# A change to a kernel

A Trainium2 kernel in raw Bass. Each change is traced through the code before it is run; then its result is given, and at the end why.

## The inputs

From the reference program:

~~~python
D_MODEL = 1024
BATCH = 1
SEQ = 1024
DEPTH = 1
CHUNK = 64
D_MIX = D_MODEL
SB_HEADS = 8
SB_HEAD_DIM = 64
D_SB = SB_HEADS * SB_HEAD_DIM
CONV_GROUPS = 8
D_CONV = D_MIX - D_SB
CONV_WIDTH = 3
Q_BLOCK = 128
D_IN_PROJ = 3 * D_SB + 3 * D_CONV
PEER_HEADS = 8
N_KEYS = 128
N_EXPERTS = N_KEYS * N_KEYS
D_KEY = 256
D_HALF = D_KEY // 2
TOPK_HALF = 16
TOPK = 16
TOKEN_BLOCK = 128
EPS = 1e-6
kernel_name = "hymba_stickbreak_shortconv_peer_block"
_drawn_inputs = setup_inputs
def setup_inputs(seed: int = 0) -> dict:
    key = jax.random.key(seed)
    ks = jax.random.split(key, 16)
    f32 = jnp.float32
    def gain(k, n):
        return (1.0 + 0.02 * jax.random.normal(k, (DEPTH, n))).astype(f32)
    return {
        "x": jax.random.normal(ks[0], (BATCH, SEQ, D_MODEL), f32),
        "norm1_g": gain(ks[1], D_MODEL),
        "w_in": jax.random.normal(ks[2], (DEPTH, D_MODEL, D_IN_PROJ), f32) * D_MODEL ** -0.5,
        "q_norm_g": gain(ks[3], SB_HEAD_DIM),
        "k_norm_g": gain(ks[4], SB_HEAD_DIM),
        "conv_w": jax.random.normal(ks[5], (DEPTH, CONV_WIDTH, D_CONV), f32) * CONV_WIDTH ** -0.5,
        "sb_out_g": gain(ks[6], D_SB),
        "conv_out_g": gain(ks[7], D_CONV),
        "w_out": jax.random.normal(ks[8], (DEPTH, D_MIX, D_MODEL), f32) * D_MIX ** -0.5,
        "norm2_g": gain(ks[9], D_MODEL),
        "peer_w_q": jax.random.normal(ks[10], (DEPTH, D_MODEL, PEER_HEADS * D_KEY), f32) * D_MODEL ** -0.5,
        "peer_sub_keys": jax.random.normal(ks[11], (DEPTH, 2, N_KEYS, D_HALF), f32) * D_HALF ** -0.5,
        "peer_u": jax.random.normal(ks[12], (DEPTH, N_EXPERTS, D_MODEL), f32) * D_MODEL ** -0.5,
        "peer_v": jax.random.normal(ks[13], (DEPTH, N_EXPERTS, D_MODEL), f32) * 0.5,
    }
def setup_inputs(seed=0):
    import zlib
    import numpy as np
    out = dict(_drawn_inputs(seed))
    spreads = {}
    factors = {'q_norm_g': 11.161,
     'k_norm_g': 15.521,
     'conv_out_g': 2.81,
     'sb_out_g': 5.178,
     'norm2_g': 3.55}
    for name, (base, spread) in spreads.items():
        noise = np.random.default_rng([zlib.crc32(name.encode()), seed]).standard_normal(out[name].shape)
        drawn = base * np.exp(spread * noise) if base else spread * noise
        out[name] = __import__('jax').numpy.asarray(drawn.astype(out[name].dtype))
    for name, factor in factors.items():
        out[name] = (out[name] * factor).astype(out[name].dtype)
    return out
~~~

## The kernel

This version passes the check below. Parts that the changes do not touch are left out, as marked.

~~~python
from contextlib import ExitStack
import concourse.bass as bass
from concourse import mybir
F32 = mybir.dt.float32
U32 = mybir.dt.uint32
I32 = mybir.dt.int32
ALU = mybir.AluOpType
ACT = mybir.ActivationFunctionType
AX_X = mybir.AxisListType.X
P = 128
D = 1024
S = 1024
BLOCKS = S // P
KD = D // P
HEADS = 8
DH = 64
DSB = HEADS * DH
CH = DSB // P
SCALE = DH ** -0.5
PH = 8
TOPK = 16
NKEYS = 128
PICKS = PH * TOPK
HALF = P // 2
PAIRS = PICKS // 2
QUARTERS = 4
QPICKS = PICKS // QUARTERS
SLOTS = 8
U_HOLD, V_HOLD = 5, SLOTS
TURN = U_HOLD + V_HOLD
CELLS = TURN + 1
W_SLOTS = 3
X_SLOTS = 3
H_SLOTS = 2
G_SLOTS = 4
S_SLOTS = 7
MIX_LAG = 3
PIECES = 48
HELD = 11
EARLY = 32
SPARE = 5
TURN_OVER = SPARE + W_SLOTS
X_AT = (28, 30)
SPARE_END = 4 * TURN_OVER - W_SLOTS
FIRST_HELD = PIECES - HELD
FIRST_ROOM = FIRST_HELD - 6
LOAD_FROM = 8
WARM = 22
EPS = 1e-6
MASKED = -1e30
TAKEN = -3e38
MAGIC = float(0x5F3759DF)
SUPER = (1, 1, 2, 2, 2)
FIRST = [sum(SUPER[:f]) for f in range(len(SUPER))]
REST_BEGIN = 3
WHEN = [(-1, -1, 16), (8, 66, 84), (72, 224, 262), (262, 470, 514), (521, 732, 775)]
RANK_TIME = [0, 2, 4, 7, 9, 11, 14, 15, 17, 20, 25]
RANK_LEAD = 34
RANK_BEGIN = 2
STORE_LATER, LOAD_LATER = 6, 10
X_LATE = 4
H2_AT = {3: 266, 5: 518, 7: 790}
PIECE_K, PIECE_V, PIECE_CONV, PIECE_OUT, PIECE_PEER = 4, 8, 12, 24, 32
EARLY_PICKS, FIRST_GATES, FIRST_PICKS = PIECE_PEER + 5, PIECE_PEER + 8, PIECE_PEER + 10
SOON = TOPK // 2
C_G1, C_CONV, C_GCV, C_GSB, C_GQ, C_GK, C_G2, C_END = 0, 8, 20, 24, 28, 29, 30, 38
def super_of(b):
    return max(f for f in range(len(SUPER)) if FIRST[f] <= b)
def heads_at_once(b):
    return max(1, min(HEADS, S // (P * (b + 1)) // 2 * 2))
def passes(b):
    return HEADS // heads_at_once(b)
PASS0 = [sum(passes(b) for b in range(b0)) for b0 in range(BLOCKS + 1)]
def cell(t):
    return -t * pow(U_HOLD, -1, TURN) % TURN
def home(f, j):
    if j >= FIRST_HELD:
        return "held", j - FIRST_HELD
    if f == 0:
        return ("early", j % CELLS) if j < EARLY else ("stream", 0)
    if f == 1 and j < SPARE_END and j % TURN_OVER < SPARE:
        return "spare", j % TURN_OVER
    if j >= FIRST_ROOM:
        kind, room = divmod(j - FIRST_ROOM, 3)
        if f <= room + 1:
            return ("vals", "keys")[kind], room + 1
    return "stream", 0
STREAM = [(f, j) for f in range(len(SUPER)) for j in range(PIECES) if home(f, j)[0] == "stream"]
PLACED = ([(0, j) for j in range(FIRST_HELD, PIECES)] + [(1, j) for j in range(SPARE)]
          + [(1, j) for j in range(FIRST_ROOM, FIRST_HELD)])
def piece_at(n, j):
    if n == 2 and PIECE_OUT <= j < PIECE_PEER:
        return PIECE_OUT + (0, 1, 4, 5, 2, 3, 6, 7)[j - PIECE_OUT]
    return j
def front_steps(f):
    n, blocks = SUPER[f], range(FIRST[f], FIRST[f] + SUPER[f])
    piece = (2.8, 2.0)[n - 1] * n
    def w(*pieces):
        if n == 1:
            return [(piece, ("w", j)) for j in pieces]
        return [(piece / 2, (half, j)) for j in pieces for half in ("v", "w")]
    def pause(ticks):
        return 0.0, ("pause", ticks)
    main = [(1.0, ("norm", blocks[0]))]
    for b in blocks[1:]:
        main += [pause(X_LATE if b >= X_SLOTS + 2 else 0), (1.0, ("norm", b))]
    main += [pause(1), (6.0, ("root1", blocks[0])), pause(6)]
    main += [(2.0, ("h_scale", b)) for b in blocks] + [pause(2)]
    main += [(3.0, ("h", b)) for b in blocks] + [(3.0, ("hT", b)) for b in blocks] + [pause(4)]
    main += w(*range(PIECE_V)) + [(1.0, ("qk_square", b)) for b in blocks] + w(8)
    main += [(6.0, ("qk_root", blocks[0]))] + w(9, 10) + [(3.0, ("qk_scale", b)) for b in blocks] + w(11)
    conv = []
    for c in range(CH):
        j = PIECE_CONV + 3 * c
        if n == 2 and c == 0:
            conv += w(j, j + 1) + [(3.0, ("qk_turn", blocks[0]))] + w(j + 2)
            conv += [(2.0 * n, ("conv", c)), (3.0, ("qk_turn", blocks[1]))]
        else:
            conv += w(*range(j, j + 3)) + [(2.0 * n, ("conv", c))]
    turns = [(b, p) for b in blocks for p in range(passes(b))]
    if n == 1:
        main += [pause(2), (3.0, ("qk_turn", blocks[0]))]
        attend = []
        for b, p in turns:
            attend += [(4.0, ("scores", b, p)), (6.0, ("stick", b, p)), (3.0, ("turn", b, p)),
                       (2.0, ("values", b, p))]
        attend += [(2.0, ("sb_turn", blocks[0])), (1.0, ("sb_sum", blocks[0])), (4.0, ("root2", blocks[0]))]
        main += conv[:3] + attend[:1] + conv[3:5] + attend[1:2] + conv[5:] + attend[2:3] + [(2.0, ("conv_sum",))]
        rest = attend[3:]
        a = 6 if f else 4
        main += rest[:-a]
        main += w(24) if f == 0 else []
        for step, j in zip(rest[-a:], range(25 if f == 0 else 24, 28)):
            main += [step] + w(j)
        main += rest[len(rest) - a + (4 if f else 3):]
        main += [(1.5, ("add", 1, 0)), (1.5, ("add", 1, 1))]
        main += w(*range(28, 32)) + [(1.5, ("add", 0, 0)), (1.5, ("add", 0, 1))]
    else:
        main += conv[:-3] + [(4.0, ("scores", *turns[0]))] + conv[-3:]
        for s in range(len(turns) + 3):
            if s >= 3:
                b, p = turns[s - 3]
                main += [(2.0, ("values", b, p))]
            if 2 <= s < len(turns) + 2:
                main += [(3.0, ("turn", *turns[s - 2]))]
            if s >= 3 and p == passes(b) - 1:
                main += [(2.0, ("sb_turn", b))]
            if 0 < s < len(turns):
                main += [(4.0, ("scores", *turns[s]))]
            if 1 <= s < len(turns) + 1:
                main += [(6.0, ("stick", *turns[s - 1]))]
            if s == 1:
                main += [(2.0, ("conv_sum",))]
            if s >= 3 and p == passes(b) - 1:
                main += [(1.0, ("sb_sum", b))]
        main += [(4.0, ("root2", blocks[0]))]
        for half in range(2):
            for part in (1, 0):
                j = 24 + 4 * half + 2 * (1 - part)
                main += w(j, j + 1) + [(1.5 * n, ("add", part, half))]
    main += [pause(2 if n == 2 else 0)] + [(4.0, ("x_turn", b)) for b in blocks]
    main += [(2.0 if n == 2 else 0.0, ("g2", blocks[0]))] if f else []
    main += [(1.0, ("h2_square", b)) for b in blocks]
    main += [(4.0, ("h2_root", blocks[0])), (2.0, ("h2", blocks[0]))]
    main += [(0.0, ("h2_copy", blocks[0]))] if f else []
    lag, peers = (1 if f == 0 else 2), []
    for j in range(PIECES - PIECE_PEER + lag):
        if j < PIECES - PIECE_PEER:
            peers += w(PIECE_PEER + j)
        if f == 0 and j % 4 == 0 and j:
            peers.insert(len(peers) - 1, (0.5, ("part", j - lag)))
            peers.insert(len(peers) - 1, (1.0, ("key_scores", j // 4 - 1)))
        elif f == 0 and j == 2:
            peers.insert(len(peers) - 1, (0.5, ("part", j - lag)))
            peers.insert(len(peers) - 1, (0.0, ("key_scores_half",)))
        elif j >= lag:
            peers += [(0.5, ("part", j - lag))]
            if (j - lag) % 4 == 3:
                peers += [(1.0, ("key_scores", (j - lag) // 4))]
    if f:
        split = 1 + max(k for k, (_, step) in enumerate(peers) if step == ("key_scores", 0))
        return main + peers[:split], peers[split:]
    place = {step: 1 + k for k, (_, step) in enumerate(peers)}
    head, e, g, z = (place[step] for step in (("key_scores", 0), ("w", EARLY_PICKS), ("w", FIRST_GATES), ("w", FIRST_PICKS)))
    once = [(1.0, (name, *part)) for name, *part in (
        ("first_rank", 0), ("first_rank", 1), ("first_turn",), ("later_rank",), ("later_sums",), ("gate", 0, 0), ("later_look",),
        ("turn_picks", 0, 0))]
    return (main + peers[:head] + [(0.0, ("h2_copy", 0))] + once[:2] + peers[head:e] + once[2:5] + peers[e:g] + once[5:6]
            + peers[g:z] + once[6:]), peers[z:]
def rank_steps(b, q):
    names = [("rank", 0), ("rank", 1), ("rank", 2), ("combine", 0), ("combine", 1), ("combine", 2), ("gate",),
             ("look_up", 0), ("look_up", 1), ("look_up", 2), ("turn_picks",)]
    return [(1.0, (name, b, q, *part)) for name, *part in names]
VECTOR_RANK = {"rank": 1.9, "combine": 1.9, "look_up": 1.8}
VECTOR_SPARE = 1.2
def vector_load(out):
    busy, over = {}, 0.0
    for tick in range(BLOCKS * PICKS):
        for f, name, *args in out.get(tick, ()):
            n = SUPER[f]
            if name == "stick":
                over += 3.6 * heads_at_once(args[0]) * P * (args[0] + 1) / S
            over += {"root1": 2.4, "hT": 1.4, "qk_root": 2.4 + 1.3 * n, "qk_scale": 1.3, "conv": 1.3 + 0.7 * n, "sb_turn": 0.7,
                     "root2": 2.4, "add": 0.8 * n, "x_turn": 1.4, "h2_root": 2.4, "h2": 2.6}.get(name, 0.0)
        busy[tick] = over
        over = max(0.0, over - VECTOR_SPARE)
    return busy
def timetable():
    out = {}
    for f in range(len(SUPER)):
        a, middle, z = WHEN[f]
        for steps, lo, hi in zip(front_steps(f), (a, middle if f else REST_BEGIN), (middle, z)):
            pauses = sum(step[1] for _, step in steps if step[0] == "pause") if hi > lo else 0
            total, so_far, paused = sum(length for length, _ in steps), 0.0, 0
            for length, step in steps:
                if step[0] == "pause":
                    paused += step[1] if hi > lo else 0
                    continue
                out.setdefault(lo + paused + int((hi - lo - pauses) * so_far / total), []).append((f, *step))
                so_far += length
    for b, tick in H2_AT.items():
        out.setdefault(tick, []).extend([(super_of(b), name, b) for name in ("g2", "h2", "h2_copy")])
    busy = vector_load(out)
    for r in range(1, BLOCKS * QUARTERS):
        before = -2
        b, q = divmod(r, QUARTERS)
        for (_, step), k in zip(rank_steps(b, q), RANK_TIME):
            start = QPICKS * r - RANK_LEAD
            tick = start + k if start >= 0 else RANK_BEGIN + k * (QPICKS * r - 10 - RANK_BEGIN) // RANK_TIME[-1]
            if step[0] in VECTOR_RANK and start >= 0:
                soon = max(before + 1, tick)
                tick = min(range(soon, soon + 4), key=lambda at: (round(busy.get(at, 0.0), 1), at))
                busy[tick] = busy.get(tick, 0.0) + VECTOR_RANK[step[0]]
            before = tick = max(before, tick)
            out.setdefault(tick, []).append((super_of(b), *step))
    return out
STEPS = timetable()
TICKS = BLOCKS * PICKS
END = TICKS + 2 + MIX_LAG
def scored(b, q):
    f = super_of(b)
    return 4 * FIRST[f] + q * SUPER[f] + (b - FIRST[f]) + 1
def nth(b, q):
    return QUARTERS * b + q + 1
def score_slot(b, q):
    return 3 + q if b % 2 else q % 3
def score_slot_before(b, q):
    if b % 2:
        return nth(b - 2, q) if b > 1 else 0
    if q == 3:
        return nth(b, 0)
    return nth(b - 2, 3 if q == 0 else q) if b else 0
def build(nc, x, wstream, chan, keys, table, out):
    with ExitStack() as ctx:
        def sb(name, shape, dt=F32):
            return ctx.enter_context(nc.sbuf_tensor(name, shape, dt))
        def ps(name, shape):
            return ctx.enter_context(nc.psum_tensor(name, shape, F32))
        def sem(name):
            return ctx.enter_context(nc.semaphore(name))
        ring = sb("ring", [P, CELLS, D])
        w_ring = sb("w_ring", [P, W_SLOTS, 1024])
        w_held = sb("w_held", [P, HELD, 1024])
        kT = sb("kT", [P, CH, S])
        vals_sb = sb("vals_sb", [P, BLOCKS, DSB])
        xs = sb("xs", [P, X_SLOTS, D])
        h2r = sb("h2r", [P, H_SLOTS, 2, D])
        hT = sb("hT", [P, KD, 2 * P])
        rb = sb("rb", [P, S])
        rc = sb("rc", [P, S])
        rd = sb("rd", [P, S])
        qT = sb("qT", [P, 2, CH, P])
        cvT = sb("cvT", [P, CH, 2 * P])
        carry = sb("carry", [P, CH, 2])
        idx_t = sb("idx_t", [P, QUARTERS, 2, TOPK], U32)
        gate_t = sb("gate_t", [P, QUARTERS, 2, TOPK])
        scores = sb("scores", [P, S_SLOTS, 512])
        gmask = sb("gmask", [P, G_SLOTS, HALF])
        wmask = sb("wmask", [P, SLOTS, HALF])
        stack = sb("stack", [P, HALF])
        ident = sb("ident", [P, P])
        band = sb("band", [P, P])
        keysT = sb("keysT", [P, 2 * NKEYS])
        ones = sb("ones", [P, 1])
        chan_sb = sb("chan_sb", [P, C_END])
        iota_f = sb("iota_f", [P, TOPK])
        top_v = sb("top_v", [P, 4, TOPK])
        top_i = sb("top_i", [P, 4, TOPK], U32)
        top_f = top_i[:].bitcast(F32)
        sum_v = sb("sum_v", [P, 2, TOPK])
        sum_p = sb("sum_p", [P, 2, TOPK], U32)
        pos = sb("pos", [P, 2, 2, TOPK], U32)
        pos_f = sb("pos_f", [P, 4 * TOPK])
        sel = pos_f[:].rearrange("p (h i k) -> p h i k", h=2, i=2)
        iota_i = pos_f[:, 0:TOPK].bitcast(I32)
        turn_src = sb("turn_src", [P, 2, 2 * TOPK])
        den = sb("den", [P, 2])
        rden = sb("rden", [P, 2])
        ss = sb("ss", [P, 4 * HEADS])
        rs_a = sb("rs_a", [P, 4 * HEADS])
        rs_t = sb("rs_t", [P, 4 * HEADS])
        ss1 = sb("ss1", [P, 2])
        inv1 = sb("inv1", [P, 2])
        invqk = sb("invqk", [P, 4 * HEADS])
        ss2 = sb("ss2", [P, 4])
        inv2 = sb("inv2", [P, 4])
        ssh = sb("ssh", [P, 2])
        invh = sb("invh", [P, 2])
        dots = sb("dots", [P, SLOTS])
        sb_sq = scores[:, 1, :]
        squares = rd
        pq = rd
        turned_over = hT[:].rearrange("p k t -> p (k t)")
        spare = (turned_over[:, 0:S], turned_over[:, S:2 * S])
        acc = ps("acc", [P, D])
        pz = ps("pz", [P, S])
        pt = ps("pt", [P, S])
        po = ps("po", [P, 512])
        small = ps("small", [P, 512])
        pick_cols, sum_cols = small[:, 0:64], small[:, 64:66]
        bank_a, bank_b, bank_c, bank_d = pz[:, 0:512], pz[:, 512:1024], pt[:, 0:512], pt[:, 512:1024]
        chan_in = sem("chan_in")
        consts_in = sem("consts_in")
        cleared = sem("cleared")
        ident_set = sem("ident_set")
        ones_set = sem("ones_set")
        band_set = sem("band_set")
        stack_set = sem("stack_set")
        iota_set = sem("iota_set")
        x_in = [sem(f"x_in{i}") for i in range(2)]
        w_in = [sem(f"w_in{i}") for i in range(W_SLOTS)]
        early_in = [sem(f"early_in{i}") for i in range(CELLS)]
        held_in = sem("held_in")
        spare_in = [sem(f"spare_in{i}") for i in range(SPARE)]
        room_in = sem("room_in")
        piece_done = sem("piece_done")
        x_squared = sem("x_squared")
        norm1 = sem("norm1")
        h_ready = sem("h_ready")
        h_turned = sem("h_turned")
        hT_ready = sem("hT_ready")
        q_kept = sem("q_kept")
        k_kept = sem("k_kept")
        v_kept = sem("v_kept")
        qk_sq = sem("qk_sq")
        qk_summed = sem("qk_summed")
        qk_norm = sem("qk_norm")
        qk_turned = sem("qk_turned")
        qkT_ready = sem("qkT_ready")
        xc_kept = sem("xc_kept")
        u_ready = sem("u_ready")
        cv_ready = sem("cv_ready")
        cvT_ready = sem("cvT_ready")
        cv_ss = sem("cv_ss")
        z_psum = sem("z_psum")
        beta_ready = sem("beta_ready")
        a_ready = sem("a_ready")
        a_turned = sem("a_turned")
        aT_ready = sem("aT_ready")
        av_done = sem("av_done")
        sb_squared = sem("sb_squared")
        sb_summed = sem("sb_summed")
        sbT_ready = sem("sbT_ready")
        added = sem("added")
        x_turned = sem("x_turned")
        h2T_ready = sem("h2T_ready")
        h2_squared = sem("h2_squared")
        invh_ready = sem("invh_ready")
        pq_ready = sem("pq_ready")
        s_part = sem("s_part")
        s_ready = sem("s_ready")
        s_half = sem("s_half")
        idx_ready = sem("idx_ready")
        idx_turned = sem("idx_turned")
        idx_kept = sem("idx_kept")
        soon_ready = sem("soon_ready")
        soon_turned = sem("soon_turned")
        soon_kept = sem("soon_kept")
        gate_kept = sem("gate_kept")
        sum_kept = sem("sum_kept")
        gate_arg = sem("gate_arg")
        gate_exp = sem("gate_exp")
        h2_ready = sem("h2_ready")
        h2_copied = sem("h2_copied")
        uv_in = [sem(f"uv_in{i}") for i in range(SLOTS)]
        dots_done = sem("dots_done")
        gmask_ready = sem("gmask_ready")
        gelu_done = sem("gelu_done")
        wmask_ready = sem("wmask_ready")
        pair_done = sem("pair_done")
        acc_free = sem("acc_free")
        x_free = sem("x_free")
        half_summed = sem("half_summed")
        last_half = sem("last_half")
        g2_set = sem("g2_set")
        y_out = [sem(f"y_out{i}") for i in range(2)]
        own_v = sem("own_v")
        def wait(eng, s, value):
            if value > 0:
                eng.wait_ge(s, value)
        def grid(ap, n):
            return ap.rearrange("p (a b) -> p a b", a=n)
        def spread(ap, n):
            return ap.unsqueeze(2).to_broadcast([ap.shape[0], ap.shape[1], n])
        def heads_of(b, p):
            m, n = heads_at_once(b), P * (b + 1)
            return [(h, 0 if m == 1 else (h % 2) * 512 + (h % m) // 2 * n) for h in range(p * m, (p + 1) * m)]
        def weights(f, j):
            kind, at = home(f, j)
            if kind == "keys":
                return kT[:, :, 2 * P * at:2 * P * (at + 1)]
            if kind == "vals":
                return vals_sb[:, 2 * at:2 * at + 2, :].rearrange("p t d -> p (t d)")
            if kind == "held":
                return w_held[:, at, :]
            if kind == "early":
                return ring[:, at, :]
            if kind == "spare":
                return (xs[:, 2, :], h2r[:, 1, 0, :], h2r[:, 1, 1, :],
                    scores[:, 3:5, :].rearrange("p s d -> p (s d)"), scores[:, 5:7, :].rearrange("p s d -> p (s d)"))[at]
            return w_ring[:, STREAM.index((f, j)) % W_SLOTS, :]
        def conv_banks(n, c):
            return (po[:], bank_a, bank_b) if n == 2 and c % 2 == 0 else (po[:], bank_c, bank_d)
        def conv_room(n):
            flat = (qT[:, 1, :, :].rearrange("p c t -> p (c t)"), scores[:, 1:3, :].rearrange("p s d -> p (s d)"))[n - 1]
            wide = n * P
            return flat[:, 0:wide], flat[:, wide:2 * wide], flat[:, 2 * wide:3 * wide + 2]
        def sticks(b, p):
            f = super_of(b)
            return (rb, rc) if SUPER[f] == 1 or (PASS0[b] + p - PASS0[FIRST[f]]) % 2 == 0 else spare
        def span(ap, b):
            m, n = heads_at_once(b), P * (b + 1)
            return ap[:, 0:n] if m == 1 else grid(ap[:], 2)[:, :, 0:m // 2 * n]
        def by_head(ap, b, lo, hi):
            m, n = heads_at_once(b), P * (b + 1)
            if m == 1:
                return ap[:, lo:n + hi]
            return grid(ap[:], 2)[:, :, 0:m // 2 * n].rearrange("p k (a n) -> p k a n", n=n)[:, :, :, lo:n + hi]
        def raw(i):
            return (rd[:], cvT[:].rearrange("p c t -> p (c t)"))[i]
        def place(t):
            b, q, r, i = t // PICKS, t % PICKS // QPICKS, t % QPICKS // 2, t % 2
            return b, q, i, r
        def staged(b):
            return rb if b % 2 else h2r[:, 0, 0, :]
        def g2_place(b):
            return pz if b else acc
        def finish_tick(b):
            return PICKS * (b + 1) + 1
        block = ctx.enter_context(nc.Block())
        @block.sync
        def _(sp):
            def source(f, j):
                here = wstream[piece_at(SUPER[f], j)]
                return here.rearrange("p (c d) -> p c d", c=CH) if home(f, j)[0] == "keys" else here
            def piece(m):
                if m >= W_SLOTS:
                    f, j = STREAM[m - W_SLOTS]
                    sp.wait_ge(piece_done, f * PIECES + j + 1)
                f, j = STREAM[m]
                sp.dma_start(weights(f, j), source(f, j)).then_inc(w_in[m % W_SLOTS], 16)
            def early_piece(j):
                wait(sp, piece_done, j - CELLS + 1)
                sp.dma_start(weights(0, j), source(0, j)).then_inc(early_in[j % CELLS], 16)
            def placed_piece(f, j):
                kind, at = home(f, j)
                landed = spare_in[at] if kind == "spare" else {"held": held_in, "vals": room_in, "keys": room_in}[kind]
                sp.dma_start(weights(f, j), source(f, j)).then_inc(landed, 16)
            def load_x(b):
                wait(sp, x_free, b - X_SLOTS + 1)
                sp.dma_start(xs[:, b % X_SLOTS, :], x[b * P:(b + 1) * P, :]).then_inc(x_in[b % 2], 16)
            def store(b):
                for half in range(1 + (b == BLOCKS - 1)):
                    cols = slice(512 * half, D if b < BLOCKS - 1 else 512 * half + 512)
                    sp.wait_ge((acc_free, last_half)[half], (b + 1, 1)[half])
                    sp.dma_start(out[b * P:(b + 1) * P, cols], staged(b)[:, cols]).then_inc(y_out[b % 2], 16)
            def front(f, name, *args):
                if name == "w":
# ... lines 479 to 492 left out
                    if f == 1 and j in X_AT:
                        sp.wait_ge(piece_done, PIECES + SPARE_END - SPARE + 1)
                        load_x(2 + X_AT.index(j))
            for b in range(SUPER[0]):
                load_x(b)
            sp.dma_start(chan_sb[:], chan).then_inc(chan_in, 16)
# ... lines 499 to 501 left out
            for k in range(-1, END):
                for step in STEPS.get(k, ()):
                    front(*step)
                for b in range(BLOCKS):
                    if k == min(finish_tick(b) + (0 if b % 2 else STORE_LATER), END - 1):
                        store(b)
                    if b >= X_SLOTS + 1 and k == finish_tick(b - X_SLOTS - 1) + MIX_LAG + (0 if b % 2 else LOAD_LATER):
                        load_x(b)
            for i in range(2):
                sp.wait_ge(y_out[i], 16 * (BLOCKS // 2 + i))
        @block.gpsimd
        def _(pool):
# ... lines 514 to 544 left out
        def _(pe):
            def turn(dst, src, tiles):
                for t in range(tiles):
                    mm = nc.tensor.transpose(dst[:, t * P:(t + 1) * P], src[:, t * P:(t + 1) * P], ident[:])
                return mm
            def by_rows(w, o, left, k0, first, last):
                for k in range(2):
                    mm = nc.tensor.matmul(o, left(k0 + k), w[:, k * 512:(k + 1) * 512],
                                          start=first and k == 0, stop=last and k == 1)
                return mm
            def by_columns(w, o, n, half_turned=0, ks=range(KD)):
                for k in ks:
                    if half_turned and k % 4 == 0:
                        pe.wait_ge(h2T_ready, half_turned + k // 4)
                    left = w[:, k // 2, k % 2 * P:(k % 2 + 1) * P] if len(w.shape) == 3 else w[:, k * P:(k + 1) * P]
                    mm = nc.tensor.matmul(o, left, hT[:, k, 0:n * P],
                                          start=(k == 0), stop=(k == KD - 1))
                return mm
            def key_scores(f, j):
                n, c = SUPER[f], j % 4
                pe.wait_ge(pq_ready, 16 * f + j - PIECE_PEER + 1)
                if c == 0:
# ... lines 567 to 575 left out
            def product(f, j, begins=True, ends=True):
                n, b0 = SUPER[f], FIRST[f]
                if begins:
                    product_waits(f, j)
# ... lines 580 to 582 left out
                if j < PIECE_CONV:
                    banks = ((bank_a, bank_b), (bank_c, bank_d), (bank_a, bank_b))[j // 4]
                    for i in blocks:
                        mm = by_rows(w, banks[i], lambda k: hT[:, k, i * P:(i + 1) * P], 2 * (j % 4),
                                     j % 4 == 0, j % 4 == 3)
                elif j < PIECE_OUT:
# ... lines 589 to 602 left out
            def product_waits(f, j):
                n, b0 = SUPER[f], FIRST[f]
                kind, at = home(f, j)
                if kind == "stream":
# ... lines 607 to 647 left out
            def g2_rows(b):
                for k in range(KD):
                    mm = nc.tensor.matmul(g2_place(b)[:, k * P:(k + 1) * P],
                                          chan_sb[:, C_G2 + k:C_G2 + k + 1].to_broadcast([P, P]), ident[:],
                                          start=True, stop=True)
                mm.then_inc(g2_set, 1)
            def front(f, name, *args):
                n, b0 = SUPER[f], FIRST[f]
                b = args[0] if args else 0
                i = b - b0
                if name == "h":
# ... lines 659 to 663 left out
                    for half in range(2):
                        cols = slice(512 * half, 512 * half + 512)
                        turn((pt, pz)[i][:, cols], (rb, rc)[i][:, cols], KD // 2).then_inc(h_turned, 1)
                if name == "v":
                    product(f, args[0], ends=False)
                if name == "w":
                    product(f, args[0], begins=n == 1)
                if name == "part":
                    key_scores(f, PIECE_PEER + args[0])
                if name == "qk_turn":
                    pe.wait_ge(qk_norm, b + 1)
                    pe.wait_ge(k_kept, f + 1)
                    wait(pe, qkT_ready, 2 * b)
                    turn(pt, (rb, rc)[i], 8).then_inc(qk_turned, 1)
                if name == "conv_sum":
                    pe.wait_ge(cvT_ready, 4 * f + 4)
# ... lines 680 to 685 left out
                    mm.then_inc(cv_ss, 1)
                if name == "scores":
                    p, keys_n = args[1], P * (b + 1)
                    pe.wait_ge(qkT_ready, 2 * b + 2)
# ... lines 690 to 706 left out
                    for h, o in here if m == 1 else ():
                        for lo in range(0, keys_n, 512):
                            hi = min(keys_n, lo + 512)
                            mm = nc.tensor.matmul(pz[:, o + lo:o + hi], query(h), key(h, lo, hi), start=True,
                                                  stop=hi < keys_n)
                        mm = nc.tensor.matmul(pz[:, o + keys_n - P:o + keys_n], ident[:], band[:],
                                              start=False, stop=True)
                    mm.then_inc(z_psum, 1)
                if name == "turn":
                    p = args[1]
                    pe.wait_ge(a_ready, PASS0[b] + p + 1)
# ... lines 718 to 721 left out
                    for h, o in heads_of(b, p):
                        mm = turn(pt[:, o:o + P * (b + 1)], here[:, o:o + P * (b + 1)], b + 1)
                    mm.then_inc(a_turned, 1)
                if name == "values":
                    p = args[1]
                    pe.wait_ge(aT_ready, PASS0[b] + p + 1)
# ... lines 728 to 737 left out
                if name == "sb_sum":
# ... lines 739 to 743 left out
                    mm.then_inc(sb_summed, 1)
                if name == "x_turn":
                    for half in range(2):
                        pe.wait_ge(added, 4 * b0 + (3 + half if n == 1 else 8))
                        turn((pz, pt)[i][:, half * 512:(half + 1) * 512], xs[:, b % X_SLOTS, half * 512:(half + 1) * 512],
                             4).then_inc(x_turned, 1)
                if name == "g2":
# ... lines 751 to 775 left out
            def small_bank(what):
                wait(pe, idx_kept, small_uses["picks"])
                wait(pe, gate_kept, small_uses["picks"])
                wait(pe, sum_kept, small_uses["sums"])
                small_uses[what] += 1
            def mix(p):
# ... lines 782 to 791 left out
                for half in range(2):
                    for i in range(2):
                        slot = (2 * p + i) % SLOTS
                        mm = nc.tensor.matmul(acc[HALF * i:HALF * i + HALF, half * 512:(half + 1) * 512],
                                              wmask[:, slot, :],
                                              ring[:, cell(2 * p + i) + 1, half * 512:(half + 1) * 512],
                                              start=False, stop=(p % PAIRS == PAIRS - 1))
                    if p == BLOCKS * PAIRS - 1 and half == 0:
                        mm.then_inc(half_summed, 1)
                mm.then_inc(pair_done, 1)
# ... lines 802 to 804 left out
            for _ in range(WARM):
                turn(acc, ident, 1)
            pe.wait_ge(chan_in, 16)
            g2_rows(0)
            for k in range(-1, END):
                done = k - MIX_LAG
                if done % 2 == 0 and 0 < done <= TICKS:
                    mix(done // 2 - 1)
                for step in STEPS.get(k, ()):
                    if step == (0, "w", PIECE_PEER):
                        pe.wait_ge(consts_in, 16)
                    front(*step)
        @block.scalar
        def _(act):
            copy = ACT.Copy
            def front(f, name, *args):
                n, b0 = SUPER[f], FIRST[f]
                b = args[0] if args else 0
                i = b - b0
# ... lines 824 to 844 left out
                if name == "qk_square":
                    act.wait_ge(k_kept, f + 1)
                    nc.scalar.activation((rc, rb)[i][:], raw(i), ACT.Square).then_inc(qk_sq, 1)
                if name == "qk_turn":
                    act.wait_ge(qk_turned, b + 1)
                    nc.scalar.activation(qT[:, i, :, :], grid(bank_c, CH), copy,
# ... lines 851 to 860 left out
                if name == "conv":
# ... lines 862 to 866 left out
                    nc.scalar.activation(cvT[:, c, 0:n * P], raw_cv, copy,
                                         scale=chan_sb[:, C_GCV + c:C_GCV + c + 1]).then_inc(cvT_ready, 1)
                if name == "scores":
                    p = args[1]
                    act.wait_ge(z_psum, PASS0[b] + p + 1)
                    act.wait_ge(qk_turned, b0 + n)
                    first = PASS0[b] + p - (n - 1)
                    wait(act, a_turned, max(first, PASS0[b0]))
                    stay, leave = sticks(b, p)
                    nc.scalar.activation(span(leave, b), span(pz, b), ACT.Sigmoid, scale=-SCALE)
                    nc.scalar.activation(span(stay, b), span(pz, b), ACT.Sigmoid, scale=SCALE).then_inc(beta_ready, 1)
                if name == "turn":
                    p = args[1]
                    act.wait_ge(a_turned, PASS0[b] + p + 1)
# ... lines 881 to 899 left out
                if name == "key_scores_half":
                    act.wait_ge(s_part, 2)
                    act.wait_ge(invh_ready, 1)
                    nc.scalar.activation(scores[:, score_slot(0, 0), 0:256], bank_a[:, 0:256], copy,
                                         scale=invh[:, 0:1]).then_inc(s_half, 1)
                if f == 0 and name == "key_scores" and args[0] == 0:
                    act.wait_ge(s_part, 4)
                    nc.scalar.activation(scores[:, score_slot(0, 0), 256:512], bank_b[:, 256:512], copy,
                                         scale=invh[:, 0:1]).then_inc(s_ready, 1)
                    nc.scalar.activation(dots[:, 1:2], ones[:], ACT.Exp)
                elif name == "key_scores":
                    q = args[0]
                    act.wait_ge(s_part, 16 * f + 4 * q + 4)
                    for t in range(n):
                        act.wait_ge(invh_ready, f + 1)
                        wait(act, idx_ready, score_slot_before(b0 + t, q))
                        nc.scalar.activation(scores[:, score_slot(b0 + t, q), :], (bank_a, bank_b)[t], copy,
                                             scale=invh[:, t:t + 1]).then_inc(s_ready, 1)
                if name == "h2_square":
# ... lines 919 to 930 left out
            def gate_mask(p):
                if 2 * p % QPICKS == 0:
                    b, q, _, _ = place(2 * p)
                    act.wait_ge(gate_kept, nth(b, q))
                for t in (2 * p, 2 * p + 1):
                    b, q, i, r = place(t)
                    a = nc.scalar.activation(gmask[:, t % G_SLOTS, :], stack[:], copy,
                                             scale=gate_t[:, q, i, r:r + 1])
                a.then_inc(gmask_ready, 1)
            def weigh(p):
                lo = 2 * p % SLOTS
                act.wait_ge(dots_done, 2 * p + 2)
                nc.scalar.activation(dots[:, lo:lo + 2], dots[:, lo:lo + 2], ACT.Gelu).then_inc(gelu_done, 1)
                act.wait_ge(gmask_ready, p + 1)
                act.wait_ge(gelu_done, p + 1)
                for t in (2 * p, 2 * p + 1):
                    slot = t % SLOTS
                    a = nc.scalar.activation(wmask[:, slot, :], gmask[:, t % G_SLOTS, :], copy,
                                             scale=dots[:, slot:slot + 1])
                a.then_inc(wmask_ready, 1)
            def finish(b):
                cols = slice(0, D if b < BLOCKS - 1 else 512)
                if b < BLOCKS - 1:
                    act.wait_ge(pair_done, (b + 1) * PAIRS)
                else:
                    act.wait_ge(half_summed, 1)
                    act.wait_ge(y_out[b % 2], 16 * (b // 2))
                nc.scalar.activation(staged(b)[:, cols], acc[:, cols], copy).then_inc(acc_free, 1)
            act.wait_ge(ones_set, 1)
            nc.scalar.activation(dots[:, 0:1], ones[:], ACT.Sigmoid)
            for k in range(-1, END):
                if k % 2 == 0 and 0 < k <= TICKS:
                    weigh(k // 2 - 1)
                for step in STEPS.get(k, ()):
                    if step == (0, "qk_turn", 0):
                        act.wait_ge(chan_in, 16)
                    front(*step)
                for b in range(BLOCKS):
                    if k == finish_tick(b):
                        finish(b)
# ... lines 971 to 975 left out
        def _(dve):
            V = nc.vector
            count = {"here": 0}
            def step(ins):
                ins.then_inc(own_v, 1)
                count["here"] += 1
            def settle(but=0):
                wait(dve, own_v, count["here"] - but)
# ... lines 984 to 1002 left out
            def stick(b, p):
                dve.wait_ge(beta_ready, PASS0[b] + p + 1)
                n = P * (b + 1)
                stay, leave = sticks(b, p)
                for h, o in heads_of(b, p):
                    back = leave[:, o:o + n][:, ::-1]
                    step(V.tensor_tensor_scan(back, back, back, 1.0, ALU.mult, ALU.bypass))
                settle()
                a = by_head(stay, b, 0, -1)
                V.tensor_tensor(a, a, by_head(leave, b, 1, 0), ALU.mult).then_inc(a_ready, 1)
            def best(c, lo):
                return sum_v[:, c, lo:lo + 8]
            def add_lists(room):
                first = top_v[:, 0:4:2, :].unsqueeze(3).to_broadcast([P, 2, TOPK, TOPK])
                second = top_v[:, 1:4:2, :].unsqueeze(2).to_broadcast([P, 2, TOPK, TOPK])
                step(V.tensor_tensor(room.rearrange("p (h i j) -> p h i j", h=2, i=TOPK), first, second, ALU.add))
            def first_rank(h):
                lists = (2 * h, 2 * h + 1)
                here = lambda c: scores[:, score_slot(0, 0), c * NKEYS:(c + 1) * NKEYS]
                few = rc[:, 64 * h:64 * h + 64]
                match = rc[:, 256 + 128 * h:384 + 128 * h].rearrange("p (i k a) -> p i k a", i=2, k=SOON)
# ... lines 1024 to 1028 left out
                for c in lists:
                    step(V.max(top_v[:, c, 0:8], here(c)))
                for c in lists:
                    settle(1)
# ... lines 1033 to 1038 left out
                settle(1)
                step(V.max(best(h, 0), few))
                settle()
                step(V.max_index(sum_p[:, h, 0:8], best(h, 0), few))
# ... lines 1043 to 1059 left out
            def first_turn():
                dve.wait_ge(soon_turned, 1)
                V.tensor_copy(idx_t[:, 0, :, 0:SOON], grid(pick_cols, 2)[:, :, 0:SOON]).then_inc(soon_kept, 1)
            def later_rank():
                here = lambda c: scores[:, score_slot(0, 0), c * NKEYS:(c + 1) * NKEYS]
                for c in range(4):
                    step(V.match_replace(here(c), top_v[:, c, 0:8], here(c), TAKEN))
                for c in range(4):
                    settle(3)
                    step(V.max(top_v[:, c, 8:16], here(c)))
                for c in range(4):
                    settle(3)
                    step(V.max_index(top_i[:, c, 8:16], top_v[:, c, 8:16], here(c)))
            def later_sums():
                room = scores[:, score_slot(0, 0), :]
                sums = lambda c: room[:, c * 256:(c + 1) * 256]
                settle()
# ... lines 1077 to 1080 left out
                for c in range(2):
                    settle(1)
                    step(V.max(best(c, 8), sums(c)))
                for c in range(2):
                    settle(1)
# ... lines 1086 to 1112 left out
            def rank(b, q, part):
                here = lambda c: scores[:, score_slot(b, q), c * NKEYS:(c + 1) * NKEYS]
                mine = ((0, 1), (2, 3), range(4))[part]
                if part == 0:
                    dve.wait_ge(s_ready, scored(b, q))
                n = len(mine)
                if part < 2:
                    for c in mine:
                        step(V.max(top_v[:, c, 0:8], here(c)))
                    for c in mine:
                        settle(n - 1)
# ... lines 1124 to 1127 left out
                if part == 2:
                    for c in mine:
                        settle(n - 1)
                        step(V.max(top_v[:, c, 8:16], here(c)))
                    for c in mine:
                        settle(n - 1)
                        step(V.max_index(top_i[:, c, 8:16], top_v[:, c, 8:16], here(c)))
            def combine(b, q, part):
                room = scores[:, score_slot(b, q), :]
                sums = lambda c: room[:, c * 256:(c + 1) * 256]
                if part == 0:
# ... lines 1139 to 1141 left out
                    for c in range(2):
                        step(V.max(best(c, 0), sums(c)))
                if part == 1:
                    for c in range(2):
# ... lines 1146 to 1150 left out
                if part == 2:
                    for c in range(2):
                        settle(1)
                        step(V.max(best(c, 8), sums(c)))
                    for c in range(2):
                        settle(1)
                        step(V.max_index(sum_p[:, c, 8:16], best(c, 8), sums(c)))
            def look_up(b, q, part):
                room = scores[:, score_slot(b, q), :]
                match = room.rearrange("p (c k a) -> p c k a", c=2, k=TOPK)
                at = lambda h: pos_f[:, 32 * h:32 * h + 32]
                def matches(h):
                    step(V.tensor_tensor(grid(room, 32), iota_f[:].unsqueeze(1).to_broadcast([P, 32, TOPK]),
                                         spread(at(h), TOPK), ALU.is_equal))
                def times(h):
                    step(V.tensor_tensor(match, match, top_f[:, 2 * h:2 * h + 2, :].unsqueeze(2)
                                         .to_broadcast([P, 2, TOPK, TOPK]), ALU.mult))
                def looked_up(h):
                    step(V.tensor_reduce(at(h), grid(room, 32), AX_X, ALU.add))
# ... lines 1170 to 1200 left out
            def front(f, name, *args):
                n, b0 = SUPER[f], FIRST[f]
                b = args[0] if args else 0
                i = b - b0
                if name == "root1":
                    dve.wait_ge(x_squared, b0 + n)
                    inverse_root(inv1[:, 0:n], ss1[:, 0:n], n, 1.0 / D, done=norm1)
                if name == "hT":
                    for half in range(2):
                        k = slice(4 * half, 4 * half + 4)
                        dve.wait_ge(h_turned, 2 * b + half + 1)
                        V.tensor_tensor(hT[:, k, i * P:(i + 1) * P], grid((pt, pz)[i][:, 512 * half:512 * half + 512], 4),
                                        spread(chan_sb[:, C_G1 + 4 * half:C_G1 + 4 * half + 4], P),
                                        ALU.mult).then_inc(hT_ready, 1)
# ... lines 1215 to 1257 left out
                if name == "add":
# ... lines 1259 to 1264 left out
                    for t in range(n):
                        o = ((bank_c, bank_d), (bank_a, bank_b))[part][half if n == 1 else t]
                        row = xs[:, (b0 + t) % X_SLOTS, half * 512:(half + 1) * 512]
                        V.scalar_tensor_tensor(row, o, inv2[:, 2 * t + part:2 * t + part + 1], row, ALU.mult,
                                               ALU.add).then_inc(added, 1)
                if name == "x_turn":
                    for half in range(2):
                        dve.wait_ge(x_turned, 2 * b + half + 1)
                        V.tensor_tensor(hT[:, 4 * half:4 * half + 4, i * P:(i + 1) * P],
                                        grid((pz, pt)[i][:, half * 512:(half + 1) * 512], 4),
                                        spread(chan_sb[:, C_G2 + 4 * half:C_G2 + 4 * half + 4], P),
# ... lines 1276 to 1307 left out
                if name == "turn_picks":
                    q = args[1]
                    dve.wait_ge(idx_turned, nth(b, q))
                    if b:
                        dve.wait_ge(gmask_ready, ((b - 1) * PICKS + (q + 1) * QPICKS) // 2)
                    turned = grid(pick_cols, 2)
                    new = SOON if b == q == 0 else 0
# ... lines 1315 to 1321 left out
            def dot(t):
                b, _, i, _ = place(t)
                u = ring[:, cell(t), :]
                if t % PICKS == 0:
                    dve.wait_ge(h2_copied, b + 1)
                dve.wait_ge(uv_in[t % SLOTS], 16 * (t // SLOTS + 1))
                V.tensor_tensor_reduce(u, u, h2r[:, b % H_SLOTS, i, :], 1.0, 0.0, ALU.mult, ALU.add,
                                       dots[:, t % SLOTS:t % SLOTS + 1]).then_inc(dots_done, 1)
            def finish_half(b):
                dve.wait_ge(pair_done, (b + 1) * PAIRS)
                dve.wait_ge(y_out[b % 2], 16 * (b // 2))
                V.tensor_copy(staged(b)[:, 512:D], acc[:, 512:D]).then_inc(last_half, 1)
# ... lines 1334 to 1337 left out
            for k in range(-1, END):
                for s in STEPS.get(k, ()):
                    if s == (0, "hT", 0):
                        dve.wait_ge(chan_in, 16)
                    front(*s)
                if 0 <= k < TICKS:
                    dot(k)
                if k == finish_tick(BLOCKS - 1):
                    finish_half(BLOCKS - 1)
def kernel(x, norm1_g, w_in, q_norm_g, k_norm_g, conv_w, sb_out_g, conv_out_g, w_out, norm2_g, peer_w_q,
           peer_sub_keys, peer_u, peer_v):
# ... lines 1349 to 1351 left out
    def by_rows(w):
        n = w.shape[1] // 512
        w = w.reshape(4, 2, P, n, 512).transpose(3, 0, 2, 1, 4)
        return w.reshape(4 * n, P, 1024)
    def by_columns(w):
        n = w.shape[1] // P
        return w.reshape(KD, P, n, P).transpose(2, 1, 0, 3).reshape(n, P, 1024)
    def conv_first(pieces):
        return pieces.reshape(2, 2, 2, P, 1024)[:, ::-1].transpose(1, 0, 2, 3, 4).reshape(8, P, 1024)
# ... lines 1361 to 1364 left out
    part = [a["w_in"][:, i * DSB:(i + 1) * DSB] for i in range(6)]
# ... lines 1366 to 1380 left out
    ins = [nc.dram_tensor(k, v.shape, F32, kind="ExternalInput").ap() for k, v in arrays.items()]
    out = nc.dram_tensor("y_out_dram", (S, D), F32, kind="ExternalOutput").ap()
# ... lines 1383 to 1386 left out
~~~

## The check

Each version is built for the chip and then run in the instruction-level simulator with its race detector on. The run must end, and the outputs must be finite and agree with the reference within bounds. A version can fail by a data race, a semaphore race, a deadlock, NaN or inf, wrong values, a read of memory that it has not written, or a refusal by the build. The simulator fills memory that was never written with NaN and refuses most reads of bytes that still belong to an earlier tile.

## Change 1, to the kernel above

~~~diff
--- before.py
+++ after.py
@@ -53,7 +53,7 @@
 SUPER = (1, 1, 2, 2, 2)
 FIRST = [sum(SUPER[:f]) for f in range(len(SUPER))]
 REST_BEGIN = 3
-WHEN = [(-1, -1, 16), (8, 66, 84), (72, 224, 262), (262, 470, 514), (521, 732, 775)]
+WHEN = [(-1, -1, 16), (8, 66, 84), (72, 212, 258), (262, 470, 514), (521, 732, 775)]
 RANK_TIME = [0, 2, 4, 7, 9, 11, 14, 15, 17, 20, 25]
 RANK_LEAD = 34
 RANK_BEGIN = 2
@@ -205,6 +205,28 @@
         busy[tick] = over
         over = max(0.0, over - VECTOR_SPARE)
     return busy
+TENSOR_TIME = {"w": 1.85, "v": 1.85, "scores": 1.8, "values": 1.4, "turn": 1.6, "hT": 0.9, "qk_turn": 0.9, "x_turn": 1.1,
+               "key_scores": 1.4, "part": 0.3}
+TENSOR_TICK, TENSOR_SUM, TENSOR_LATE = 2.68, 0.97, 1.0
+def levelled(wanted):
+    out, queues, late = {}, [[] for _ in SUPER], 0.0
+    for tick in sorted(wanted):
+        for step in wanted[tick]:
+            queues[step[0]].append((tick, step))
+    for tick in range(min(wanted), BLOCKS * PICKS):
+        late = max(0.0, late + TENSOR_SUM - TENSOR_TICK) if tick >= 0 else 0.0
+        for queue in queues:
+            while queue and queue[0][0] <= tick:
+                step = queue[0][1]
+                needs = TENSOR_TIME.get(step[1], 0.0) if tick >= 0 else 0.0
+                if needs and late + needs > TENSOR_LATE + TENSOR_TIME["w"]:
+                    break
+                if step[1] == "hT" and step[0] and queues[step[0] - 1]:
+                    break
+                late += needs
+                out.setdefault(tick, []).append(step)
+                queue.pop(0)
+    return out
 def timetable():
     out = {}
     for f in range(len(SUPER)):
@@ -218,6 +240,7 @@
                     continue
                 out.setdefault(lo + paused + int((hi - lo - pauses) * so_far / total), []).append((f, *step))
                 so_far += length
+    out = levelled(out)
     for b, tick in H2_AT.items():
         out.setdefault(tick, []).extend([(super_of(b), name, b) for name in ("g2", "h2", "h2_copy")])
     busy = vector_load(out)
~~~

### Trace

1. The diff, hunk by hunk.
   - `WHEN[2]` goes from (72, 224, 262) to (72, 212, 258), so the super of blocks 2 and 3 is spread over other ticks.
   - `TENSOR_TIME` and `levelled` are new. There is one queue per super, and a costed step is held while `late + needs > 2.85`. A zero-cost step at the head of its queue is not held by load. `hT` is held until the previous super's queue is empty.
   - `out = levelled(out)` runs before `H2_AT` and the rank steps are added. No buffer, bank, semaphore or operand changes; only the order of `STEPS`, shared by the sync, tensor, scalar and vector queues, changes.

2. The start. At tick -1 `needs` is 0, so every super 0 step wanted there is emitted in order. `key_scores` (0, 1) is placed before `w` 42, so it stays at tick -1, ahead of `rank` (0, 1) at tick 2. The rest of super 0 costs about 14 over ticks 3 to 16, against 1.71 (2.68 - 0.97) per tick. It ends at about 16, and `h` of block 1 is wanted at 18. No inversion appears here.

3. Can a late `key_scores` block `rank` on the vector queue? `rank` waits `s_ready >= scored(b, q)`. ACT's `weigh` at an even tick k waits `dots_done >= k`. If `rank` stands at tick R (even) and `key_scores` at R + 2 or later, vector never issues `dot(R)`, ACT stops in `weigh`, and the queues lock. The critical case is super 4: `rank` (6, 0) starts at 32 * 24 - 34 = 734, and `key_scores` 0 is wanted at 540 + int(192 * 496 / 497) = 731.

4. Super 4 by hand. Pieces 24 to 31 start at 695 and keep pace. `v` 32 comes at 721, `w` 32 at 722, `w` 33 at 724, `w` 34 at 726, `v` 35 at 728, `w` 35 at 729, `w` 36 at 731, `v` 37 at 733, and `w` 37 with part 3 at 734. There `late` is 2.29, so `key_scores` (1.4) waits to 735, where 0.58 + 1.4 fits. ACT has no `weigh` at 735, and the one at 734 needs only dots 0 to 733. PE's mix at 735 takes picks up to 731. The margin is one tick, but this closes.

5. Super 2, `rank` (2, 0) at 222. The main length is 377 with 15 ticks of pause, so `key_scores` 0 is wanted at 211. Pieces 24 to 31 fill ticks 180 to 196. The peers run from 203: `w` 35 at 211, `w` 36 at 213, `w` 37 at 216, `key_scores` 0 at 217. That is before 222, and the move of `WHEN[2]` pays for the delay. Super 3 wants 469 and slips a few ticks, before 478.

6. `H2_AT` steps at 266, 518 and 790. The rest of a two-block super costs about 45, or 27 ticks, inside windows of 43 to 46. Those queues are empty by then, so g2 of block 3 in `pz` follows the last key scores of super 2.

7. Super 1 has a narrow window: 8 to 66 for about 85 units of tensor cost. The length is 201.4, with 15 ticks of pause. Run by hand:
   - `w` 0 at 24, `w` 7 at 31, `w` 8 at 33, `w` 11 at 36, `qk_turn` at 37, `w` 12 at 38.
   - `scores` at 41, `w` 17 at 44, `w` 23 at 51, `turn` at 52, second `scores` at 54.
   - `w` 24 at 55, `w` 27 at 60, `w` 31 at 64, `x_turn` at 65.
   - `w` 32 at 66, `w` 35 at 70, `w` 37 at 72, `key_scores` 0 at 73.

   `rank` (1, 0) starts at 94, so that wait is safe.

8. The rest of super 1 was wanted from 66 to 84. It now runs `w` 38 at 75, `w` 39 at 76, `w` 40 at 77, `w` 41 at 79, `key_scores` 1 at 80, `w` 42 at 81, `w` 43 at 82, nothing at 83 (1.01 + 1.85 = 2.86), `w` 44 at 84. Pieces 45 to 47 and `key_scores` 2 and 3 remain, about seven ticks more, to roughly 91.

9. Which super 2 steps pass them? `h_scale` falls at 81. `h` of block 2 is wanted at 72 + 9 + int(125 * 12 / 377) = 84, and `h` of block 3 at 81 + int(125 * 15 / 377) = 85. `"h"` is not in `TENSOR_TIME`, so `needs` is 0. The guard is `step[1] == "hT"`, which does not name it. Both `h` steps are thus emitted at 84 and 85, before super 1's last key scores, while both `hT` steps wait to about 91. Before the change, super 1 ended by 84 and the `h` steps came at 85 and 86.

10. What does `h` do on PE? The branch `if name == "h":` is printed, then partly left out, then `turn((pt, pz)[i]..., (rb, rc)[i]...)` with `h_turned`. Vector reads `(pt, pz)[i]` only under `hT`. `x_turn` and `qk_turn` are single steps for PE and reader; `h` and `hT` look like the PE half and the vector half of one exchange. Block 3 has i = 1, so the turn goes to `pz`.

11. `pz` is also `bank_a` and `bank_b`. ACT copies super 1's key scores out of `bank_a` and then raises `s_ready`. The turn into `pz` needs that last copy finished: `s_ready` 8, from `key_scores` (1, 3). The Trainium skill's PSUM page states that TensorE and a reader in one bank and quadrant collide unless a semaphore separates them, so the `h` branch ought to wait on it. That wait would be in left-out lines.

12. With such a wait, PE at tick 85 waits for `s_ready` 8, whose matmuls stand later in its own queue, at about 91. The Trainium skill's PSUM page has MATMULs start and complete in program order, so PE cannot pass the wait. ACT then starves, and everything stops.

13. If no such wait is there, the turned block 3 sits in `pz` from 85, key scores 3 of super 1 overwrite `bank_a`, and vector reads it at `hT`. That gives an unordered bank access or wrong values. Only if the hidden lines put the turn under `hT` does the inversion become harmless.

14. Weighing. The rank margins hold, the tightest by one tick at 735. The inversion of `h` (84, 85) against super 1's `key_scores` 2 and 3 follows from the printed timetable. The likeliest first failure is a PE wait that only later PE work can satisfy; a race or wrong values come second. The forecast is a deadlock, with doubt left by the hidden part of the `h` branch.

Verdict before the run: it deadlocks (chance of passing: 27 in 100).

### Result

The version failed with a data race.

~~~text
PsumBankConflict: PSUM bank conflict (core 0): PE WRITE(pt) and the earlier Activation READ(pt) both use PSUM bank 5, partitions 0-31, and nothing orders them: the earlier instruction is Activation instruction #306 and engine PE is only synchronized with Activation instructions through #302.
Prior Instruction I-12584 : ACT Activation wait:S[s_part]>=24 out=[dt.float32@rd_set+768:[[1024, 128], [1, 128]]] in=[dt.float32@pt_set+512:[[1024, 128], [1, 128]], 0, 1, 0] func=ActivationFunctionType.Copy  update:S[pq_ready]++1
Current Instruction I-6710 :  PE Matmult out=[dt.float32@pt_set+512:[[1024, 128], [1, 128]]] in=[dt.float32@ident_set:[[128, 128], [1, 128]], dt.float32@rb_set+512:[[1024, 128], [1, 128]]] start_tensor_calc=True stop_tensor_calc=True is_transpose=True tile_size=(128, 128) tile_position=(0, 0) 
~~~

## Trying a fix

Step 9 found this: `h` of block 2 passes super 1's held steps. PE's transpose from `rb` writes `pt` at +512 while Activation #306 reads `pt` for `pq_ready`; PE has synchronized only through #302. The guard has to hold `h` too; `hT` follows it in the queue.

~~~diff
--- before.py
+++ after.py
@@ -222,5 +222,5 @@
                 if needs and late + needs > TENSOR_LATE + TENSOR_TIME["w"]:
                     break
-                if step[1] == "hT" and step[0] and queues[step[0] - 1]:
+                if step[1] in ("h", "hT") and step[0] and queues[step[0] - 1]:
                     break
                 late += needs
~~~

With `h` held, all of super 1's `key_scores` and `part` steps come first on PE, and their `pq_ready` waits cover every copy out of `pt` before the turn. `h` then shares a tick with the first `hT`, whose wait PE can satisfy. The remaining risk is a hidden order that other delayed or zero-cost steps break, or the one-tick rank margin at 735; the trace finds room for both. Chance of passing: 77 in 100.

The patched version passed the check.

The pass confirms that holding `h` removes the conflict and that no second fault shows in the simulator; the patched version was not run on a chip. It cures, giving up only the early issue of `h`. That `h` "then shares a tick with the first `hT`" was not shown: `hT` costs 0.9 and load may hold it later. `TENSOR_TIME` still charges `"hT"` for transposes that PE issues under `h`.

## Why change 1 failed

Unordered TensorE and ScalarE accesses to one PSUM bank and quadrant can collide, or the turn can overwrite an unread product. The rule comes from the message and from the Trainium skill's PSUM page, so a chip run is at risk (not run). Before the change, PE met `pe.wait_ge(pq_ready, 16 * f + j - PIECE_PEER + 1)` for part 15, a wait for 32, ahead of `h`; that covered every query product of super 1.

The trace in hindsight. Step 9 found the real inversion, and the guard that misses `"h"`. Step 10 then followed only block 3, "so the turn goes to `pz`". It skipped block 2, which has i = 0, takes `pt` and is issued first. Step 11 kept to `pz` and considered only the key-score copies.

The printed code pointed to the rest, although the bank of a query product stands in left-out lines: `conv_banks` shows `bank_c` and `bank_d` in use for convolution products, which hints at the banks of `pt` without proving it for query products, `pq_ready` is the wait that PE meets in `key_scores`, and at tick 84 parts for recent pieces were still ahead.

Step 11 said the branch "ought to wait" on `s_ready`, and step 12 built the deadlock on that unseen wait. No printed line shows that wait, and the run, which stopped at the race, did not test it. The known fact, an order lost because later waits no longer precede the turn, pointed to a race. Step 13 held that outcome but step 14 ranked it second, and step 13's example was `pz`, not `pt`.

Step 3 treated only an even R. For odd R a `key_scores` at R + 1 already locks, since `weigh` there waits for `dot(R)`. Step 4's 735 after an even 734 is unaffected.

To carry over. When a scheduler begins to delay steps and guards one by name, check which engine acts under that name, then list the waits in the delayed steps that used to order PSUM banks reused by the step now issued early. Take every bank the step can use, starting with the first block.
